# A change to a kernel

A Trainium2 kernel in Tile for eight cores. Each change is traced through the code before it is run; then its result is given, and at the end why.

## The inputs

From the reference program:

~~~python
D_MODEL = 1024
BATCH = 1
SEQ = 1024
DEPTH = 1
D_MIX = D_MODEL
D_A = D_MIX // 2
D_B = D_MIX - D_A
HEAD_DIM = 64
N_GROUPS_A = D_A // HEAD_DIM
N_GROUPS_B = D_B // HEAD_DIM
K_SHORT = 3
K_CONFORMER = 31
K_FFN = 3
D_FF = 2816
D_IN = 3 * D_A + 2 * D_B
RMS_EPS = 1e-6
LN_EPS = 1e-5
kernel_name = "hybrid_shortconv_conformer_convffn_block"
_drawn_inputs = setup_float32
def setup_float32(seed: int = 0) -> dict:
    key = jax.random.key(0)
    ks = jax.random.split(key, 16)
    f32 = jnp.float32
    def nrm(k, shape, scale):
        return jax.random.normal(k, shape, f32) * scale
    return {
        "x": jax.random.normal(ks[0], (BATCH, SEQ, D_MODEL), f32),
        "norm_mix_g": 1.0 + nrm(ks[1], (DEPTH, D_MODEL), 0.05),
        "w_in": nrm(ks[2], (DEPTH, D_MODEL, D_IN), D_MODEL ** -0.5),
        "conv_a_w": nrm(ks[3], (DEPTH, K_SHORT, D_A), K_SHORT ** -0.5),
        "conv_b_w": nrm(ks[4], (DEPTH, K_CONFORMER, D_B), K_CONFORMER ** -0.5),
        "conv_b_b": nrm(ks[5], (DEPTH, D_B), 0.02),
        "ln_b_g": 1.0 + nrm(ks[6], (DEPTH, D_B), 0.05),
        "ln_b_b": nrm(ks[7], (DEPTH, D_B), 0.02),
        "w_out": nrm(ks[8], (DEPTH, D_MIX, D_MODEL), D_MIX ** -0.5),
        "norm_ffn_g": 1.0 + nrm(ks[9], (DEPTH, D_MODEL), 0.05),
        "w_gate": nrm(ks[10], (DEPTH, D_MODEL, D_FF), D_MODEL ** -0.5),
        "w_up": nrm(ks[11], (DEPTH, D_MODEL, D_FF), D_MODEL ** -0.5),
        "conv_ffn_w": nrm(ks[12], (DEPTH, K_FFN, D_FF), K_FFN ** -0.5),
        "w_down": nrm(ks[13], (DEPTH, D_FF, D_MODEL), D_FF ** -0.5),
        "norm_final_g": 1.0 + nrm(ks[14], (D_MODEL,), 0.05),
    }
def setup_float32(seed=0):
    import zlib
    import numpy as np
    out = dict(_drawn_inputs(seed))
    spreads = {}
    factors = {'conv_b_b': 4.19, 'ln_b_b': 7.642}
    for name, (base, spread) in spreads.items():
        noise = np.random.default_rng([zlib.crc32(name.encode()), seed]).standard_normal(out[name].shape)
        drawn = base * np.exp(spread * noise) if base else spread * noise
        out[name] = __import__('jax').numpy.asarray(drawn.astype(out[name].dtype))
    for name, factor in factors.items():
        out[name] = (out[name] * factor).astype(out[name].dtype)
    return out
def setup_inputs():
    return {k: jnp.asarray(v).astype(jnp.bfloat16) for k, v in setup_float32(0).items()}
~~~

## The kernel

This version passes the check below. Lines that stand in the diff are not repeated here, as marked.

~~~python
import concourse.bass as bass
from concourse import mybir
from concourse.libnrt import (
    TRN2_NUM_CORES_PER_NODE as NODE,
    PhysicalAddress,
    get_dma_mask_from_physical,
    logical_to_physical_core_id,
)
from concourse.kernels.custom_comms.operand import DstId, remote_transfer
BF = mybir.dt.bfloat16
F32 = mybir.dt.float32
ACT = mybir.ActivationFunctionType
ALU = mybir.AluOpType
S, D, DFF = 1024, 1024, 2816
HALO = 16
NT = 288
XP = 96
# ... lines 18 to 23 stand in the diff
        "conv_b_w": (None, None, "hbm"),
        "conv_b_b": (None, "hbm"),
        "w_gate": (None, None, "hbm"),
        "w_up": (None, None, "hbm"),
        "conv_ffn_w": (None, None, "hbm"),
        "w_down": (None, "hbm", None),
    }
def _phys(arm, r):
    lg = arm.logical - arm.logical % 8 + r
    return logical_to_physical_core_id(lg, arm.node_id_4 & 1, trn_type="TRN2")
def _split_engines(src, dsts, per):
    taken, masks = 0, []
    for d in dsts:
        free = get_dma_mask_from_physical(src, d) & ~taken
        mine = [e for e in range(16) if free >> e & 1][:per]
        assert len(mine) == per
        m = sum(1 << e for e in mine)
        taken |= m
        masks.append(m)
    return masks
def kernel(tc, ins, outs):
# ... lines 45 to 50 stand in the diff
        tc.tile_pool(name="wts", bufs=1) as wts,
        tc.tile_pool(name="act", bufs=1) as act,
# ... lines 53 to 58 stand in the diff
        xt = [act.tile([XP, D], BF, name=f"xt{j}") for j in range(3)]
        xo = act.tile([65, 2, D], BF, name="xo")
        wi = {s: wts.tile([128, KD, 256], BF, name=f"wi{s}") for s in range(5)}
        wo = wts.tile([128, 8, D], BF, name="wo")
        FC = [(0, 4), (4, 8), (8, 11)]
# ... lines 64 to 88 stand in the diff
        V.memset(onb[:], 1.0)
        onl = cst.tile([128, 128], BF, name="onl")
# ... lines 91 to 245 stand in the diff
                A.activation(th[:], gt[:], ACT.Tanh, scale=0.5)
                pv_ = proj(SEG_V, i)
                vr = wrk2.tile([128, NT], BF, name="vr")
                V.scalar_tensor_tensor(vr[:], pv_[:], 0.5, R[:], ALU.mult, ALU.mult)
                u = act.tile([128, NT + 4], BF, name=f"u{i}")
# ... lines 251 to 266 stand in the diff
                        PE.matmul(pu[32 * s:32 * s + 32, :], idb[:, 32 * g:32 * g + 32], U[i][:, s:s + NW],
                                  start=True, stop=True, tile_position=(0, 32 * s), skip_group_check=True)
                    if g % 2 == 0:
# ... lines 270 to 335 stand in the diff
                return XM[dt // 3][:, dt % 3, :]
            for dt in range(8):
# ... lines 338 to 367 stand in the diff
                    (m,) = _split_engines(me, [pp], 16)
# ... lines 369 to 447 stand in the diff
~~~

## The check

Each version is built for the chip and then run in the instruction-level simulator with its race detector on. The run must end, and the outputs must be finite and agree with the reference within bounds. A version can fail by a data race, a semaphore race, a deadlock, NaN or inf, wrong values, a read of memory that it has not written, or a refusal by the build. The simulator fills memory that was never written with NaN and refuses most reads of bytes that still belong to an earlier tile. Tile gives a tile its slot at its first write; tiles of one tag take their slots in the order in which the code first writes them, while other ready work may be reordered; a deadlock over slots is found when the kernel is built. The race detector takes semaphore waits and drains, with what follows from them, as order. Queue order serves between TensorE's matmuls and transposes, except in the row-tile case below; on another engine it does not order a compute instruction's write after an earlier compute instruction's read, whatever the distance. It also counts as data races, when nothing orders them, two engines on one PSUM bank and 32-partition quadrant, reads included; two matmuls from different row tiles of one tiling mode into one bank and quadrant; and two Pool instructions in which different Q7 cores both read or both write the same 16 partitions, the cores being counted from each operand's start partition. A wait on an engine's compute instruction covers its earlier compute instructions. Most reads of SBUF or PSUM bytes last written under another tensor's name are refused, padding included.

## Change 1, to the kernel above

~~~diff
--- before.py
+++ after.py
@@ -18,6 +18,7 @@
 NB = 130
 NF = 11
 KD = D // 128
+DQ = D // 4
 def input_shard_spec():
     return {
         "conv_a_w": (None, None, "hbm"),
@@ -45,6 +46,7 @@
     nc = tc.nc
     out = outs[0]
     PE, V, A, G, SP = nc.tensor, nc.vector, nc.scalar, nc.gpsimd, nc.sync
+    ET = mybir.EngineType
     I = {k: v for k, v in ins.items()}
     with (
         tc.tile_pool(name="cst", bufs=1) as cst,
@@ -53,6 +55,7 @@
         tc.tile_pool(name="wrk", bufs=3) as wrk,
         tc.tile_pool(name="wrk2", bufs=2) as wrk2,
         tc.psum_pool(name="psb", bufs=8) as psb,
+        tc.manual_schedule(engines={ET.SP, ET.PE, ET.Pool}),
     ):
         def bank(shape, dt=F32):
             return psb.tile(shape, dt, name="bank", tag="bank")
@@ -64,25 +67,27 @@
         wg = [wts.tile([128, KD, (b - a) * 128], BF, name=f"wg{a}") for a, b in FC]
         wu = [wts.tile([128, KD, (b - a) * 128], BF, name=f"wu{a}") for a, b in FC]
         wd = [wts.tile([128, (b - a), D], BF, name=f"wd{a}") for a, b in FC]
-        NV = 65
-        vrow = cst.tile([NV, 128], BF, name="vrow")
+        NVA, NVB = 16, 49
+        vrA = cst.tile([NVA, 128], BF, name="vrA")
+        vrB = cst.tile([NVB, 128], BF, name="vrB")
         cw = cst.tile([32, 256], BF, name="cw")
-        gfin = cst.tile([128, D], BF, name="gfin")
+        gfin = cst.tile([128, DQ], BF, name="gfin")
         mask = cst.tile([128, NB], F32, name="mask")
         zero_d = nc.inline_tensor(__import__("numpy").zeros((128, 1), dtype="float32"), name="zcol")
         A.preload_act_table_set("silu_and_others")
+        wz = cst.tile([128, 512], BF, name="wz")
+        V.memset(wz[:], 0.0)
         V.memset(xt[0][0:HALO, :], 0.0)
         V.memset(xt[2][64:XP, :], 0.0)
-        V.memset(xo[0:1, 0, :], 0.0)
-        V.memset(xo[64:65, 1, :], 0.0)
-        V.memset(cw[:], 0.0)
-        V.memset(mask[:], 1.0)
         idf = cst.tile([128, 128], F32, name="idf")
         G.memset(idf[:], 1.0)
         G.affine_select(out=idf[:], in_=idf[:], pattern=[[-1, 128]], compare_op=ALU.is_equal,
                         fill=0.0, base=0, channel_multiplier=1)
+        G.memset(xo[0:1, 0, :].bitcast(F32), 0.0)
+        G.memset(xo[64:65, 1, :].bitcast(F32), 0.0)
         idb = cst.tile([128, 128], BF, name="idb")
         V.tensor_copy(idb[:], idf[:])
+        V.memset(cw[:], 0.0)
         onf = cst.tile([128, 128], F32, name="onf")
         V.memset(onf[:], 1.0)
         onb = cst.tile([128, 128], BF, name="onb")
@@ -91,155 +96,130 @@
         V.memset(onl[:], 1.0 / 512)
         nhalf = cst.tile([128, 4], F32, name="nhalf")
         V.memset(nhalf[:], -0.5)
+        epl = cst.tile([1, 65], F32, name="epl")
+        V.memset(epl[:], 512 * 1e-5)
+        V.memset(mask[:], 1.0)
         w_in = I["w_in"][0].rearrange("(k p) (s h c) -> s h p k c", p=128, s=5, h=2)
-        w_out = I["w_out"][0].rearrange("(ab h j p) d -> ab h p j d", ab=2, h=2, j=2, p=128)
+        w_out = I["w_out"][0].rearrange("(b j p) d -> b p j d", b=4, p=128)
         x = I["x"][0]
         SEG_H, SEG_BG, SEG_CG, SEG_V, SEG_G = range(5)
-        def rows(vec, n):
-            return vec.rearrange("(o n) -> o n", n=n)
-        off = {}
-        o = 0
-        def vload(name, src, n):
-            nonlocal o
-            A.dma_start(out=vrow[o:o + n, :], in_=src)
-            off[name] = o
-            o += n
-        vload("gm", rows(I["norm_mix_g"][0], 128), 8)
-        vload("gf", rows(I["norm_ffn_g"][0], 128), 8)
-        for t in range(3):
-            vload(f"ca{t}", rows(I["conv_a_w"][0][t], 128), 2)
-        vload("cbb", rows(I["conv_b_b"][0], 128), 2)
-        for t in range(3):
-            vload(f"cf{t}", rows(I["conv_ffn_w"][0][t], 128), NF)
+        for arm in tc.SwitchCoreId([ET.SP], n=NODE):
+            r = arm.logical % 8
+            base = 256 * (r // 2) - HALO
+            for j in (1, 0, 2):
+                lo, hi = base + XP * j, base + XP * (j + 1)
+                a, b = max(lo, 0), min(hi, S)
+                SP.dma_start(out=xt[j][a - lo:b - lo, :], in_=x[a:b, :])
+        def rows(vec):
+            return vec.rearrange("(o n) -> o n", n=128)
+        def rows2(mat):
+            return mat.rearrange("t (o n) -> (t o) n", n=128)
+        A.dma_start(out=vrA[0:8, :], in_=rows(I["norm_mix_g"][0]))
         A.dma_start(out=cw[0:31, :], in_=I["conv_b_w"][0])
-        off["lg"], off["lb"] = o, o + 4
-        with tc.manual_schedule(engines={mybir.EngineType.SP}):
-            for arm in tc.SwitchCoreId([mybir.EngineType.SP], n=NODE):
-                r = arm.logical % 8
-                q, h = r // 2, r % 2
-                base = 256 * q - HALO
-                for j in range(3):
-                    lo, hi = base + XP * j, base + XP * (j + 1)
-                    a, b = max(lo, 0), min(hi, S)
-                    SP.dma_start(out=xt[j][a - lo:b - lo, :], in_=x[a:b, :])
-                lg = I["ln_b_g"][0].rearrange("(h j p) -> h j p", h=2, p=128)
-                lb = I["ln_b_b"][0].rearrange("(h j p) -> h j p", h=2, p=128)
-                for hh in range(2):
-                    src = h if hh == 0 else 1 - h
-                    SP.dma_start(out=vrow[off["lg"] + 2 * hh:off["lg"] + 2 * hh + 2, :], in_=lg[src])
-                    SP.dma_start(out=vrow[off["lb"] + 2 * hh:off["lb"] + 2 * hh + 2, :], in_=lb[src])
-                for s in (SEG_G, SEG_V, SEG_CG, SEG_H, SEG_BG):
-                    SP.dma_start(out=wi[s][:], in_=w_in[s, h])
-                b0 = 256 * q + 128 * h - 1
-                for a in range(2):
-                    lo = b0 + 65 * a
-                    c, d = max(lo, 0), min(lo + 65, S)
-                    SP.dma_start(out=xo[c - lo:d - lo, a, :], in_=x[c:d, :])
-                if r == 0:
-                    SP.dma_start(out=mask[:, 0:1], in_=zero_d[:])
-                if r == 7:
-                    SP.dma_start(out=mask[:, NB - 1:NB], in_=zero_d[:])
-                for ab in range(2):
-                    for hh in range(2):
-                        src = h if hh == 0 else 1 - h
-                        SP.dma_start(out=wo[:, ab * 4 + hh * 2:ab * 4 + hh * 2 + 2, :], in_=w_out[ab, src])
-            wgs = I["w_gate"][0].rearrange("(k p) c -> p k c", p=128)
-            wus = I["w_up"][0].rearrange("(k p) c -> p k c", p=128)
-            wds = I["w_down"][0].rearrange("(f p) d -> p f d", p=128)
-            for c, (a, b) in enumerate(FC):
-                SP.dma_start(out=wg[c][:], in_=wgs[:, :, a * 128:b * 128])
-                SP.dma_start(out=wu[c][:], in_=wus[:, :, a * 128:b * 128])
-            for c, (a, b) in enumerate(FC):
-                SP.dma_start(out=wd[c][:], in_=wds[:, a:b, :])
-            SP.dma_start(out=gfin[:], in_=I["norm_final_g"][:].partition_broadcast(128))
+        A.dma_start(out=vrA[8:14, :], in_=rows2(I["conv_a_w"][0]))
+        A.dma_start(out=vrA[14:16, :], in_=rows(I["conv_b_b"][0]))
+        for arm in tc.SwitchCoreId([ET.SP], n=NODE):
+            r = arm.logical % 8
+            q, h = r // 2, r % 2
+            for s in (SEG_G, SEG_V, SEG_H, SEG_CG, SEG_BG):
+                SP.dma_start(out=wi[s][:], in_=w_in[s, h])
+            b0 = 256 * q + 128 * h - 1
+            for a in range(2):
+                lo = b0 + 65 * a
+                c, d = max(lo, 0), min(lo + 65, S)
+                SP.dma_start(out=xo[c - lo:d - lo, a, :], in_=x[c:d, :])
+            if r == 0:
+                SP.dma_start(out=mask[:, 0:1], in_=zero_d[:])
+            if r == 7:
+                SP.dma_start(out=mask[:, NB - 1:NB], in_=zero_d[:])
+        offB = {"gf": 0, "lg": 8, "lb": 12, "cf0": 16, "cf1": 16 + NF, "cf2": 16 + 2 * NF}
+        SP.dma_start(out=vrB[8:12, :], in_=rows(I["ln_b_g"][0]))
+        SP.dma_start(out=vrB[12:16, :], in_=rows(I["ln_b_b"][0]))
+        SP.dma_start(out=vrB[0:8, :], in_=rows(I["norm_ffn_g"][0]))
+        SP.dma_start(out=vrB[16:49, :], in_=rows2(I["conv_ffn_w"][0]))
+        for b in (2, 3, 0, 1):
+            SP.dma_start(out=wo[:, 2 * b:2 * b + 2, :], in_=w_out[b])
+        wgs = I["w_gate"][0].rearrange("(k p) c -> p k c", p=128)
+        wus = I["w_up"][0].rearrange("(k p) c -> p k c", p=128)
+        wds = I["w_down"][0].rearrange("(f p) d -> p f d", p=128)
+        for c, (a, b) in enumerate(FC):
+            SP.dma_start(out=wg[c][:], in_=wgs[:, :, a * 128:b * 128])
+            SP.dma_start(out=wu[c][:], in_=wus[:, :, a * 128:b * 128])
+        for c, (a, b) in enumerate(FC):
+            SP.dma_start(out=wd[c][:], in_=wds[:, a:b, :])
+        for s in range(4):
+            SP.dma_start(out=gfin[32 * s:32 * s + 32, :],
+                         in_=I["norm_final_g"][DQ * s:DQ * s + DQ].partition_broadcast(32))
         CV = act.tile([128, 4, NB], BF, name="CV")
         YA = act.tile([128, 4, NB], BF, name="YA")
         HP = act.tile([128, KD, NB], BF, name="HP")
-        DR = act.tile([128, D], BF, name="DR")
-        res = act.tile([128, 2, 8, 512], BF, name="res")
-        G.memset(res[:].rearrange("p a b c -> p (a b c)").bitcast(F32), 0.0)
+        DR = act.tile([128, 2, 512], BF, name="DR")
+        res = act.tile([128, 4, 8, DQ], BF, name="res")
         with tc.collective(replica_groups=[list(range(8))],
-                           shared_outs=[CV[:], YA[:], HP[:], DR[:], res[:]], sems=6) as cc:
-            s_cv, s_ya, s_h, s_d, s_f0, s_f1 = cc.sems
-            pv = bank([128, 128], BF)
-            PE.transpose(pv[:, :NV], vrow[:], idb[:NV, :NV])
-            vec = cst.tile([128, NV], F32, name="vec")
-            V.tensor_copy(vec[:], pv[:, :NV])
-            def col(name, i):
-                return vec[:, off[name] + i:off[name] + i + 1]
+                           shared_outs=[CV[:], YA[:], HP[:], DR[:], res[:]], sems=9) as cc:
+            s_cv, s_ya, s_h, s_d0, s_d1, *s_f = cc.sems
+            pz = bank([128, 512])
+            for _ in range(7):
+                PE.matmul(pz[:], wz[:, 0:128], wz[:], start=True, stop=True, skip_group_check=True)
+            pv = bank([128, NVA], BF)
+            PE.transpose(pv[:], vrA[:], idb[:NVA, :NVA])
+            vA = cst.tile([128, NVA], F32, name="vA")
+            V.tensor_copy(vA[:], pv[:])
             xT = act.tile([128, KD, NT], BF, name="xT")
             ssq = act.tile([XP, 3], F32, name="ssq")
-            for j in range(3):
+            junk = act.tile([128, D], BF, name="junk")
+            pw = None
+            for n, j in enumerate((1, 0, 2)):
                 pt = bank([128, KD, XP], BF)
                 for k in range(KD):
                     PE.transpose(pt[:, k, :], xt[j][:, k * 128:(k + 1) * 128], idb[:XP, :XP])
                 V.tensor_tensor(xT[:, :, XP * j:XP * (j + 1)], pt[:],
-                                vec[:, off["gm"]:off["gm"] + 8].unsqueeze(2).to_broadcast([128, KD, XP]),
-                                ALU.mult)
-                junk = act.tile([128, D], BF, name="junk", tag="junk")
+                                vA[:, 0:8].unsqueeze(2).to_broadcast([128, KD, XP]), ALU.mult)
                 A.activation(junk[:XP, :], xt[j][:], ACT.Square, accum_out=ssq[:, j:j + 1])
+                if n == 0:
+                    pw = bank([128, 8, 8])
+                    for g in range(8):
+                        for s in range(4):
+                            PE.matmul(pw[32 * s:32 * s + 32, g, :], cw[:, 32 * g:32 * g + 32],
+                                      idb[0:32, s:s + 29:4], start=True, stop=True,
+                                      tile_position=(0, 32 * s), skip_group_check=True)
             ms = act.tile([XP, 3], F32, name="ms")
             V.tensor_scalar(ms[:], ssq[:], 1.0 / D, 1e-6, ALU.mult, ALU.add)
             rs = act.tile([XP, 3], F32, name="rs")
             G.tensor_tensor(rs[:], ms[:], nhalf[:XP, :3], ALU.pow)
-            pr = bank([128, NT])
-            for j in range(3):
-                dg = wrk2.tile([XP, XP], F32, name="dg")
-                V.tensor_scalar_mul(dg[:], idf[:XP, :XP], rs[:, j:j + 1])
-                PE.matmul(pr[:, XP * j:XP * (j + 1)], onf[:XP, :], dg[:], start=True, stop=True)
-            R = act.tile([128, NT], F32, name="R")
-            V.tensor_copy(R[:], pr[:])
-            R2 = act.tile([128, NT], F32, name="R2")
-            G.tensor_tensor(R2[:], R[:], R[:], ALU.mult)
-            pw = bank([128, 8, 8])
-            for g in range(8):
-                for s in range(4):
-                    PE.matmul(pw[32 * s:32 * s + 32, g, :], cw[:, 32 * g:32 * g + 32],
-                              idb[0:32, s:s + 29:4], start=True, stop=True, tile_position=(0, 32 * s),
-                              skip_group_check=True)
             m32 = cst.tile([128, 32], F32, name="m32")
             V.tensor_reduce(m32[:], idf[:].rearrange("p (j c) -> p c j", c=32), mybir.AxisListType.X, ALU.add)
             wst = cst.tile([128, 64], F32, name="wst")
-            V.tensor_copy(wst[:], pw[:].rearrange("p g k -> p (g k)"))
+            A.copy(wst[:], pw[:].rearrange("p g k -> p (g k)"))
             W4 = cst.tile([128, 64, 32], BF, name="W4")
-            G.tensor_tensor(W4[:], wst[:].unsqueeze(2).to_broadcast([128, 64, 32]),
-                            m32[:].unsqueeze(1).to_broadcast([128, 64, 32]), ALU.mult)
-            def token_rstd(nm, parts, scale, eps):
-                n = len(parts)
-                pc = bank([65, n, 2])
-                for m, (src, ch) in enumerate(parts):
-                    for a in range(2):
-                        for j in range(ch):
-                            PE.matmul(pc[:, m, a:a + 1], src[:, j, 65 * a:65 * a + 65], onb[:, 0:1],
-                                      start=(j == 0), stop=(j == ch - 1), skip_group_check=True)
-                ve = act.tile([65, 2], F32, name=f"ve_{nm}")
-                if n == 1:
-                    V.tensor_scalar(ve[:], pc[:, 0, :], scale, eps, ALU.mult, ALU.add)
-                else:
-                    mc = act.tile([65, 2], F32, name=f"mc_{nm}")
-                    V.tensor_scalar_mul(mc[:], pc[:, 0, :], scale)
-                    m2 = act.tile([65, 2], F32, name=f"m2_{nm}")
-                    V.tensor_tensor(m2[:], mc[:], mc[:], ALU.mult)
-                    vv = act.tile([65, 2], F32, name=f"vv_{nm}")
-                    V.scalar_tensor_tensor(vv[:], pc[:, 1, :], scale, m2[:], ALU.mult, ALU.subtract)
-                    V.tensor_scalar(ve[:], vv[:], 0.0, eps, ALU.max, ALU.add)
-                rc = act.tile([65, 2], F32, name=f"rc_{nm}")
-                G.tensor_tensor(rc[:], ve[:], nhalf[:65, 0:2], ALU.pow)
-                pb = bank([128, NB])
-                for a in range(2):
-                    dg = act.tile([65, 65], F32, name=f"dg_{nm}{a}")
-                    V.tensor_scalar_mul(dg[:], idf[:65, :65], rc[:, a:a + 1])
-                    PE.matmul(pb[:, 65 * a:65 * a + 65], onf[:65, :], dg[:], start=True, stop=True)
-                return pb
-            def proj(seg, i, lo=0, hi=NT):
+            for i in range(2):
+                G.tensor_tensor(W4[:, 32 * i:32 * i + 32, :],
+                                wst[:, 32 * i:32 * i + 32].unsqueeze(2).to_broadcast([128, 32, 32]),
+                                m32[:].unsqueeze(1).to_broadcast([128, 32, 32]), ALU.mult)
+            def proj(seg, i, lo=0, hi=NT, mid=None):
                 p = bank([128, NT])
                 for k in range(KD):
                     PE.matmul(p[:, lo:hi], wi[seg][:, k, 128 * i:128 * (i + 1)], xT[:, k, lo:hi],
                               start=(k == 0), stop=(k == KD - 1))
+                    if mid and k == 3:
+                        mid()
                 return p
+            NW = 286
+            u4 = act.tile([128, 8, NW], BF, name="u4")
+            Yt = act.tile([128, 4, 258], BF, name="Yt")
+            R = act.tile([128, NT], F32, name="R")
+            R2 = act.tile([128, NT], F32, name="R2")
             U = []
-            for i in range(2):
+            def gated(i):
                 pg = proj(SEG_G, i)
+                if i == 0:
+                    pr = bank([128, NT])
+                    for j in range(3):
+                        dg = wrk2.tile([XP, XP], F32, name="dg")
+                        V.tensor_scalar_mul(dg[:], idf[:XP, :XP], rs[:, j:j + 1])
+                        PE.matmul(pr[:, XP * j:XP * (j + 1)], onf[:XP, :], dg[:], start=True, stop=True)
+                    V.tensor_copy(R[:], pr[:])
+                    G.tensor_tensor(R2[:], R[:], R[:], ALU.mult)
                 gt = wrk2.tile([128, NT], BF, name="gt")
                 V.tensor_tensor(gt[:], pg[:], R[:], ALU.mult)
                 th = wrk2.tile([128, NT], BF, name="th")
@@ -251,16 +231,7 @@
                 G.memset(u[:, NT:], 0.0)
                 V.scalar_tensor_tensor(u[:, :NT], th[:], 1.0, vr[:], ALU.add, ALU.mult)
                 U.append(u)
-            Yt = act.tile([128, 4, 258], BF, name="Yt")
-            CA = []
-            for i in range(2):
-                pc = proj(SEG_CG, i, 14, 274)
-                ca = wrk2.tile([128, 260], F32, name="ca")
-                V.tensor_tensor(ca[:], pc[:, 14:274], R2[:, 14:274], ALU.mult)
-                CA.append(ca)
-            NW = 286
-            u4 = act.tile([128, 8, NW], BF, name="u4")
-            for i in range(2):
+            def replicate(i):
                 for g in range(4):
                     pu = bank([128, NW])
                     for s in range(4):
@@ -270,66 +241,111 @@
                         A.copy(u4[:, 4 * i + g, :], pu[:])
                     else:
                         V.tensor_copy(u4[:, 4 * i + g, :], pu[:])
-            CC = []
-            for i in range(2):
-                ph = proj(SEG_H, i, 14, 274)
-                ch = wrk2.tile([128, 260], BF, name="ch")
-                V.tensor_tensor(ch[:], ph[:, 14:274], CA[i][:], ALU.mult)
-                CC.append(ch)
-            for i in range(2):
+            def conv_b(i):
                 pc = bank([128, 258])
                 for k in range(8):
                     for g in range(4):
                         PE.matmul(pc[32 * g:32 * g + 32, :], W4[:, (4 * i + g) * 8 + k, :],
                                   u4[:, 4 * i + g, 4 * k:4 * k + 258], start=(k == 0), stop=(k == 7),
                                   tile_position=(0, 32 * g), skip_group_check=True)
-                A.activation(Yt[:, 2 + i, :], pc[:], ACT.Identity, bias=col("cbb", i))
+                A.activation(Yt[:, 2 + i, :], pc[:], ACT.Identity, bias=vA[:, 14 + i:15 + i])
             def pair_send(idx, dst, sem):
-                for arm in tc.SwitchCoreId([mybir.EngineType.Pool], n=NODE):
+                for arm in tc.SwitchCoreId([ET.Pool], n=NODE):
                     r = arm.logical % 8
                     h = r % 2
                     me, pa = _phys(arm, r), _phys(arm, r ^ 1)
                     masks = _split_engines(me, [me, me, pa, pa], 4)
                     tr = []
                     for t, (m, d) in enumerate(zip(masks, (me, me, pa, pa))):
-                        own = t < 2
                         a = PhysicalAddress.from_phys(d)
-                        blk = h if own else 1 - h
+                        blk = h if t < 2 else 1 - h
                         j = t % 2
                         tr.append(remote_transfer(
                             dst_ids=[DstId(rid=a.rid, pnc=a.pnc)], dma_engine_mask=m, remote_sem=sem.sem,
                             src=Yt[:, idx + j, 128 * blk:128 * blk + NB],
-                            dst=dst[:, (0 if own else 2) + j, :]))
+                            dst=dst[:, 2 * h + j, :]))
                     cc.remote_dma_fused(tr)
                 cc.wait_inc(sem, 16, acquire=[dst[:]])
+            C4 = [None, None]
+            HH = [None, None]
+            def a_h(i):
+                ph = proj(SEG_H, i, 14, 274)
+                hh = wrk2.tile([128, 260], F32, name="hh")
+                V.tensor_tensor(hh[:], ph[:, 14:274], R2[:, 14:274], ALU.mult)
+                HH[i] = hh
+            def a_cg(i, mid=None):
+                pc = proj(SEG_CG, i, 14, 274, mid)
+                ch = wrk2.tile([128, 260], BF, name="ch")
+                V.tensor_tensor(ch[:], pc[:, 14:274], HH[i][:], ALU.mult)
+                c1 = wrk2.tile([128, 258], F32, name="c1", tag="cx")
+                A.activation(c1[:], ch[:, 0:258], ACT.Copy, scale=vA[:, 8 + i:9 + i])
+                c2 = wrk2.tile([128, 258], F32, name="c2", tag="cy")
+                V.scalar_tensor_tensor(c2[:], ch[:, 1:259], vA[:, 10 + i:11 + i], c1[:], ALU.mult, ALU.add)
+                c3 = wrk2.tile([128, 258], F32, name="c3", tag="cx")
+                V.scalar_tensor_tensor(c3[:], ch[:, 2:260], vA[:, 12 + i:13 + i], c2[:], ALU.mult, ALU.add)
+                c4 = wrk2.tile([128, 258], F32, name="c4")
+                G.tensor_tensor(c4[:], c3[:], R[:, 15:273], ALU.mult)
+                C4[i] = c4
+            def a_bg(i):
+                pb = proj(SEG_BG, i, 15, 273)
+                V.tensor_tensor(Yt[:, i, :], pb[:, 15:273], C4[i][:], ALU.mult)
+            def col_sums(pc, m, src, ch, extra=None):
+                for a in range(2):
+                    for j in range(ch):
+                        PE.matmul(pc[:, m, a:a + 1], src[:, j, 65 * a:65 * a + 65], onb[:, 0:1],
+                                  start=(j == 0), stop=(j == ch - 1 and not extra), skip_group_check=True)
+                    if extra:
+                        PE.matmul(pc[:, m, a:a + 1], extra[:], onf[0:1, 0:1], start=False, stop=True,
+                                  skip_group_check=True)
+            def to_all(rc, nm):
+                pb = bank([128, NB])
+                for a in range(2):
+                    dg = act.tile([65, 65], F32, name=f"dg_{nm}{a}")
+                    V.tensor_scalar_mul(dg[:], idf[:65, :65], rc[:, a:a + 1])
+                    PE.matmul(pb[:, 65 * a:65 * a + 65], onf[:65, :], dg[:], start=True, stop=True)
+                return pb
+            gated(0)
+            gated(1)
+            replicate(0)
+            a_h(0)
+            replicate(1)
+            conv_b(0)
+            conv_b(1)
             pair_send(2, CV, s_cv)
-            for i in range(2):
-                c1 = wrk2.tile([128, 258], F32, name="c1", tag="cx")
-                V.tensor_scalar_mul(c1[:], CC[i][:, 0:258], col("ca0", i))
-                c2 = wrk2.tile([128, 258], F32, name="c2", tag="cy")
-                V.scalar_tensor_tensor(c2[:], CC[i][:, 1:259], col("ca1", i), c1[:], ALU.mult, ALU.add)
-                c3 = wrk2.tile([128, 258], F32, name="c3", tag="cx")
-                V.scalar_tensor_tensor(c3[:], CC[i][:, 2:260], col("ca2", i), c2[:], ALU.mult, ALU.add)
-                c4 = wrk2.tile([128, 258], F32, name="c4", tag="cy")
-                G.tensor_tensor(c4[:], c3[:], R[:, 15:273], ALU.mult)
-                pb = proj(SEG_BG, i, 15, 273)
-                V.tensor_tensor(Yt[:, i, :], pb[:, 15:273], c4[:], ALU.mult)
-            pair_send(0, YA, s_ya)
+            a_cg(0)
+            a_h(1)
             sq = act.tile([128, 4, NB], BF, name="sq")
             A.activation(sq[:], CV[:], ACT.Square)
+            pcl = bank([65, 2, 2])
             pst = bank([128, NB])
-            for j in range(4):
-                PE.matmul(pst[:], onl[:], CV[:, j, :], start=(j == 0), stop=(j == 3))
-            lr = token_rstd("ln", [(CV, 4), (sq, 4)], 1.0 / 512, 1e-5)
-            mu = act.tile([128, NB], F32, name="mu")
-            V.tensor_copy(mu[:], pst[:])
+            rcl = act.tile([65, 2], F32, name="rcl")
             cen = act.tile([128, 4, NB], BF, name="cen")
-            V.tensor_tensor(cen[:], CV[:], mu[:].unsqueeze(1).to_broadcast([128, 4, NB]), ALU.subtract)
-            nrm = act.tile([128, 4, NB], BF, name="nrm")
-            V.tensor_tensor(nrm[:], cen[:], lr[:].unsqueeze(1).to_broadcast([128, 4, NB]), ALU.mult)
-            YB = act.tile([128, 4, NB], BF, name="YB")
-            for j in range(4):
-                A.activation(YB[:, j, :], nrm[:, j, :], ACT.Silu, bias=col("lb", j), scale=col("lg", j))
+            def ln_stats():
+                col_sums(pcl, 0, CV, 4)
+                col_sums(pcl, 1, sq, 4, epl)
+                for j in range(4):
+                    PE.matmul(pst[:], onl[:], CV[:, j, :], start=(j == 0), stop=(j == 3), skip_group_check=True)
+                m2 = act.tile([65, 2], F32, name="m2")
+                A.activation(m2[:], pcl[:, 0, :], ACT.Square, scale=1.0 / 512)
+                ve = act.tile([65, 2], F32, name="ve")
+                V.scalar_tensor_tensor(ve[:], pcl[:, 1, :], 1.0 / 512, m2[:], ALU.mult, ALU.subtract)
+                vx = act.tile([65, 2], F32, name="vx")
+                V.tensor_scalar_max(vx[:], ve[:], 1e-5)
+                G.tensor_tensor(rcl[:], vx[:], nhalf[:65, 0:2], ALU.pow)
+                mu = act.tile([128, NB], F32, name="mu")
+                A.copy(mu[:], pst[:])
+                V.tensor_tensor(cen[:], CV[:], mu[:].unsqueeze(1).to_broadcast([128, 4, NB]), ALU.subtract)
+            a_cg(1, ln_stats)
+            a_bg(0)
+            a_bg(1)
+            pair_send(0, YA, s_ya)
+            pvb = bank([128, NVB], BF)
+            PE.transpose(pvb[:], vrB[:], idb[:NVB, :NVB])
+            vB = cst.tile([128, NVB], F32, name="vB")
+            V.tensor_copy(vB[:], pvb[:])
+            def colB(name, i):
+                return vB[:, offB[name] + i:offB[name] + i + 1]
+            lr = to_all(rcl, "ln")
             DT = [(0, 3), (3, 6), (6, 8)]
             XM = [bank([128, b - a, NB]) for a, b in DT]
             def xm(dt):
@@ -338,30 +354,80 @@
                 for a in range(2):
                     PE.matmul(xm(dt)[:, 65 * a:65 * a + 65], xo[:, a, dt * 128:(dt + 1) * 128], idb[:65, :65],
                               start=(dt % 3 == 0 and a == 0), stop=False, skip_group_check=True)
-            for c in range(8):
+            nrm = act.tile([128, 4, NB], BF, name="nrm")
+            YB = act.tile([128, 4, NB], BF, name="YB")
+            for j in range(0, 4, 2):
+                V.tensor_tensor(nrm[:, j:j + 2, :], cen[:, j:j + 2, :],
+                                lr[:].unsqueeze(1).to_broadcast([128, 2, NB]), ALU.mult)
+            for j in range(4):
+                A.activation(YB[:, j, :], nrm[:, j, :], ACT.Silu, bias=colB("lb", j), scale=colB("lg", j))
                 for dt in range(8):
-                    y = YA[:, c, :] if c < 4 else YB[:, c - 4, :]
-                    PE.matmul(xm(dt), wo[:, c, dt * 128:(dt + 1) * 128], y, start=False, stop=(c == 7),
+                    PE.matmul(xm(dt), wo[:, 4 + j, dt * 128:(dt + 1) * 128], YB[:, j, :], start=False, stop=False,
                               skip_group_check=True)
             hT = act.tile([128, KD, NB], BF, name="hT")
             hs = act.tile([128, KD, NB], BF, name="hs")
             xr = act.tile([128, KD, NB], BF, name="xr")
             for b, (a, e) in enumerate(DT):
+                for j in range(4):
+                    for dt in range(a, e):
+                        PE.matmul(xm(dt), wo[:, j, dt * 128:(dt + 1) * 128], YA[:, j, :], start=False,
+                                  stop=(j == 3), skip_group_check=True)
                 V.tensor_tensor(hT[:, a:e, :], XM[b][:],
-                                vec[:, off["gf"] + a:off["gf"] + e].unsqueeze(2).to_broadcast([128, e - a, NB]),
-                                ALU.mult)
+                                vB[:, a:e].unsqueeze(2).to_broadcast([128, e - a, NB]), ALU.mult)
                 A.activation(hs[:, a:e, :], XM[b][:], ACT.Square)
             for b, (a, e) in enumerate(DT):
                 A.copy(xr[:, a:e, :], XM[b][:])
-            rf = token_rstd("ffn", [(hs, KD)], 1.0 / D, 1e-6)
+            ST = [act.tile([128, NF, 128], BF, name=f"st{b}") for b in range(2)]
             RF = act.tile([128, NB], F32, name="RF")
+            def chunk(f):
+                c = 0 if f < 4 else 1 if f < 8 else 2
+                return c, (f - FC[c][0]) * 128
+            def unit_mm(blk, f):
+                H = hT if blk == 0 else HP
+                c, fo = chunk(f)
+                p = bank([128, NB + 128])
+                for k in range(KD):
+                    PE.matmul(p[:, :NB], wg[c][:, k, fo:fo + 128], H[:, k, :], start=(k == 0), stop=(k == KD - 1),
+                              skip_group_check=True)
+                for k in range(KD):
+                    PE.matmul(p[:, NB:], wu[c][:, k, fo:fo + 128], H[:, k, 1:129], start=(k == 0),
+                              stop=(k == KD - 1), skip_group_check=True)
+                return p
+            def unit_el(blk, f, p):
+                if blk == 0:
+                    gs = wrk.tile([128, NB], BF, name="gs")
+                    V.tensor_tensor(gs[:], p[:, :NB], RF[:], ALU.mult)
+                else:
+                    gs = p
+                t1 = wrk.tile([128, 128], F32, name="t1")
+                A.activation(t1[:], gs[:, 1:129], ACT.Copy, scale=colB("cf1", f))
+                t2 = wrk.tile([128, 128], F32, name="t2")
+                V.scalar_tensor_tensor(t2[:], gs[:, 0:128], colB("cf0", f), t1[:], ALU.mult, ALU.add)
+                t3 = wrk.tile([128, 128], F32, name="t3")
+                V.scalar_tensor_tensor(t3[:], gs[:, 2:130], colB("cf2", f), t2[:], ALU.mult, ALU.add)
+                si = wrk.tile([128, 128], BF, name="si")
+                A.activation(si[:], t3[:], ACT.Silu)
+                if blk == 0:
+                    sr = wrk.tile([128, 128], BF, name="sr")
+                    G.tensor_tensor(sr[:], si[:], RF[:, 1:129], ALU.mult)
+                    si = sr
+                V.tensor_tensor(ST[blk][:, f, :], p[:, NB:], si[:], ALU.mult)
+            pend = [unit_mm(0, 0), unit_mm(0, 1)]
+            pcf = bank([65, 1, 2])
+            col_sums(pcf, 0, hs, KD)
+            vf = act.tile([65, 2], F32, name="vf")
+            V.tensor_scalar(vf[:], pcf[:, 0, :], 1.0 / D, 1e-6, ALU.mult, ALU.add)
+            rcf = act.tile([65, 2], F32, name="rcf")
+            G.tensor_tensor(rcf[:], vf[:], nhalf[:65, 0:2], ALU.pow)
+            pend += [unit_mm(0, 2), unit_mm(0, 3)]
+            rf = to_all(rcf, "ffn")
             V.tensor_tensor(RF[:], rf[:], mask[:], ALU.mult)
             hN = act.tile([128, KD, NB], BF, name="hN")
             for k in range(0, KD, 4):
                 G.tensor_tensor(hN[:, k:k + 4, :], hT[:, k:k + 4, :],
                                 RF[:].unsqueeze(1).to_broadcast([128, 4, NB]), ALU.mult)
             def partner_send(dst, src, sem):
-                for arm in tc.SwitchCoreId([mybir.EngineType.Pool], n=NODE):
+                for arm in tc.SwitchCoreId([ET.Pool], n=NODE):
                     r = arm.logical % 8
                     me, pp = _phys(arm, r), _phys(arm, r ^ 1)
                     a = PhysicalAddress.from_phys(pp)
@@ -369,79 +435,81 @@
                     cc.remote_dma(dst, src, remote_sem=sem, pid=a.pnc, routing_id=a.rid, dma_engine_mask=m)
                 cc.wait_inc(sem, 16, acquire=[dst])
             partner_send(HP[:], hN[:], s_h)
-            ST = [act.tile([128, NF, 128], BF, name=f"st{b}") for b in range(2)]
-            for blk in range(2):
-                H = hT if blk == 0 else HP
+            for f in range(NF):
+                unit_el(0, f, pend[f])
+                if f + 4 < NF:
+                    pend.append(unit_mm(0, f + 4))
+            for f in range(NF):
+                unit_el(1, f, unit_mm(1, f))
+            dp = act.tile([128, 2, 512], BF, name="dp")
+            for half, sem in ((0, s_d0), (1, s_d1)):
+                p = bank([128, 512])
                 for f in range(NF):
-                    c = 0 if f < 4 else 1 if f < 8 else 2
-                    fo = (f - FC[c][0]) * 128
-                    pg = bank([128, NB])
-                    for k in range(KD):
-                        PE.matmul(pg[:], wg[c][:, k, fo:fo + 128], H[:, k, :], start=(k == 0), stop=(k == KD - 1))
-                    pu = bank([128, 128])
-                    for k in range(KD):
-                        PE.matmul(pu[:], wu[c][:, k, fo:fo + 128], H[:, k, 1:129], start=(k == 0), stop=(k == KD - 1))
-                    if blk == 0:
-                        gs = wrk.tile([128, NB], BF, name="gs")
-                        V.tensor_tensor(gs[:], pg[:], RF[:], ALU.mult)
-                    else:
-                        gs = pg
-                    t1 = wrk.tile([128, 128], F32, name="t1")
-                    A.activation(t1[:], gs[:, 1:129], ACT.Copy, scale=col("cf1", f))
-                    t2 = wrk.tile([128, 128], F32, name="t2")
-                    V.scalar_tensor_tensor(t2[:], gs[:, 0:128], col("cf0", f), t1[:], ALU.mult, ALU.add)
-                    t3 = wrk.tile([128, 128], F32, name="t3")
-                    V.scalar_tensor_tensor(t3[:], gs[:, 2:130], col("cf2", f), t2[:], ALU.mult, ALU.add)
-                    si = wrk.tile([128, 128], BF, name="si")
-                    A.activation(si[:], t3[:], ACT.Silu)
-                    if blk == 0:
-                        sr = wrk.tile([128, 128], BF, name="sr")
-                        G.tensor_tensor(sr[:], si[:], RF[:, 1:129], ALU.mult)
-                        si = sr
-                    V.tensor_tensor(ST[blk][:, f, :], pu[:], si[:], ALU.mult)
-            def down(ps, st, half, start, stop):
-                for f in range(NF):
-                    c = 0 if f < 4 else 1 if f < 8 else 2
-                    PE.matmul(ps[:], st[:, f, :], wd[c][:, f - FC[c][0], 512 * half:512 * half + 512],
-                              start=(start and f == 0), stop=(stop and f == NF - 1), skip_group_check=True)
-            dp = act.tile([128, D], BF, name="dp")
-            for half in range(2):
-                p = bank([128, 512])
-                down(p, ST[1], half, True, True)
-                A.copy(dp[:, 512 * half:512 * half + 512], p[:])
-            partner_send(DR[:], dp[:], s_d)
-            E = []
-            fs = act.tile([128, 2], F32, name="fs")
-            for half in range(2):
-                p = bank([128, 512])
-                for j in range(4):
-                    PE.matmul(p[:, 128 * j:128 * j + 128], xr[:, 4 * half + j, 1:129], idb[:],
-                              start=(j == 0), stop=False, skip_group_check=True)
-                down(p, ST[0], half, False, False)
-                PE.matmul(p[:], idb[:], DR[:, 512 * half:512 * half + 512], start=False, stop=True,
-                          skip_group_check=True)
-                jk = act.tile([128, D], BF, name="jk", tag="junk")
-                A.activation(jk[:, :512], p[:], ACT.Square, accum_out=fs[:, half:half + 1])
-                E.append(p)
-            fm = act.tile([128, 1], F32, name="fm")
-            V.tensor_tensor(fm[:], fs[:, 0:1], fs[:, 1:2], ALU.add)
-            fe = act.tile([128, 1], F32, name="fe")
-            V.tensor_scalar(fe[:], fm[:], 1.0 / D, 1e-6, ALU.mult, ALU.add)
-            fr = act.tile([128, 1], F32, name="fr")
-            G.tensor_tensor(fr[:], fe[:], nhalf[:, 0:1], ALU.pow)
-            fin = act.tile([128, 2, 512], BF, name="fin")
-            for half, sem in ((0, s_f0), (1, s_f1)):
-                V.scalar_tensor_tensor(fin[:, half, :], E[half][:], fr[:], gfin[:, 512 * half:512 * half + 512],
-                                       ALU.mult, ALU.mult)
-                for arm in tc.SwitchCoreId([mybir.EngineType.Pool], n=NODE):
+                    c, fo = chunk(f)
+                    PE.matmul(p[:], ST[1][:, f, :], wd[c][:, fo // 128, 512 * half:512 * half + 512],
+                              start=(f == 0), stop=(f == NF - 1), skip_group_check=True)
+                A.copy(dp[:, half, 0:256], p[:, 0:256])
+                V.tensor_copy(dp[:, half, 256:512], p[:, 256:512])
+                partner_send(DR[:, half, :], dp[:, half, :], sem)
+            Qm = cst.tile([128, 4, 32], F32, name="Qm")
+            V.tensor_copy(Qm[:], m32[:].unsqueeze(1).to_broadcast([128, 4, 32]))
+            fin = act.tile([128, 4, DQ], BF, name="fin")
+            fs = act.tile([128, 4], F32, name="fs")
+            E = [bank([128, DQ]) for _ in range(4)]
+            drf = DR[:].rearrange("p a b -> p (a b)")
+            def own(p, fa, fb):
+                t0 = 32 * p
+                if fa == 0:
+                    for j in range(2):
+                        for s in range(4):
+                            PE.matmul(E[p][32 * s:32 * s + 32, 128 * j:128 * j + 128],
+                                      xr[:, 2 * s + j, 1 + t0:33 + t0], idb[:], start=(j == 0), stop=False,
+                                      tile_position=(0, 32 * s), skip_group_check=True)
+                for f in range(fa, fb):
+                    c, fo = chunk(f)
+                    for s in range(4):
+                        PE.matmul(E[p][32 * s:32 * s + 32, :], ST[0][:, f, t0:t0 + 32],
+                                  wd[c][:, fo // 128, DQ * s:DQ * s + DQ], start=False, stop=False,
+                                  tile_position=(0, 32 * s), skip_group_check=True)
+            def received(p):
+                for s in range(4):
+                    PE.matmul(E[p][32 * s:32 * s + 32, :], idb[:, 32 * p:32 * p + 32], drf[:, DQ * s:DQ * s + DQ],
+                              start=False, stop=True, tile_position=(0, 32 * s), skip_group_check=True)
+                jk = wrk2.tile([128, DQ], BF, name="jk")
+                A.activation(jk[:], E[p][:], ACT.Square, accum_out=fs[:, p:p + 1])
+            def finish(p):
+                pq = bank([128, 1])
+                PE.matmul(pq[:], Qm[:].rearrange("p a b -> p (a b)"), fs[:, p:p + 1], start=True, stop=True)
+                fe = wrk2.tile([128, 1], F32, name="fe")
+                V.tensor_scalar(fe[:], pq[:], 1.0 / D, 1e-6, ALU.mult, ALU.add)
+                fr = wrk2.tile([128, 1], F32, name="fr")
+                G.tensor_tensor(fr[:], fe[:], nhalf[:, 0:1], ALU.pow)
+                V.scalar_tensor_tensor(fin[:, p, :], E[p][:], fr[:], gfin[:], ALU.mult, ALU.mult)
+                for arm in tc.SwitchCoreId([ET.Pool], n=NODE):
                     r = arm.logical % 8
                     me, zz = _phys(arm, r), _phys(arm, 0)
                     a = PhysicalAddress.from_phys(zz)
                     m = get_dma_mask_from_physical(me, zz)
-                    cc.remote_dma(res[:, half, r, :], fin[:, half, :], remote_sem=sem, pid=a.pnc,
+                    cc.remote_dma(res[:, p, r, :], fin[:, p, :], remote_sem=s_f[p], pid=a.pnc,
                                   routing_id=a.rid, dma_engine_mask=m)
                     if r == 0:
                         n = sum(bin(get_dma_mask_from_physical(_phys(arm, i), zz)).count("1") for i in range(8))
-                        cc.wait_inc(sem, n, acquire=[res[:, half]])
-                ov = out[0].rearrange("(r p) (v d) -> p v r d", p=128, v=2)
-                (SP if half == 0 else A).dma_start(out=ov[:, half], in_=res[:, half])
+                        cc.wait_inc(s_f[p], n, acquire=[res[:, p]])
+                ov = out[0].rearrange("(r v t) (s c) -> v s t r c", v=4, t=32, c=DQ)
+                for arm in tc.SwitchCoreId([ET.SP], n=NODE):
+                    if arm.logical % 8 == 0:
+                        for s in range(4):
+                            SP.dma_start(out=ov[p, s], in_=res[32 * s:32 * s + 32, p])
+            own(0, 0, NF)
+            own(1, 0, 4)
+            received(0)
+            own(1, 4, NF)
+            received(1)
+            finish(0)
+            own(2, 0, NF)
+            received(2)
+            finish(1)
+            own(3, 0, NF)
+            received(3)
+            finish(2)
+            finish(3)
~~~

### Trace

1. Hunks in order.
 - `DQ`=256 and `ET` are added.
 - `manual_schedule` now covers SP, PE and Pool for the whole kernel.
 - `vrow` splits into `vrA` (16 rows) and `vrB` (49); `gfin` shrinks to [128,256]; `wz` is new.
 - The two `xo` edge memsets move from V to G; `epl` is new; the `cw` and `mask` memsets move.
 - Loads are reordered; `w_out` and the LN vectors take natural channel order.
 - `DR`, `res` and the semaphores (6 to 9) change, and the `res` memset goes.
 - The PE stream is reordered: `gated`, `a_h`, `a_cg(mid)`, `ln_stats`, `unit_mm`.
 - The tail is rebuilt as four 32-token pieces, `E[0..3]`, with `Qm`, and output from core 0 only.

2. Vectors. `vrA` holds 8 rows of gain, 6 of `conv_a_w` (row 8+2t+i) and 2 of bias. The reads `vA[:, 8+i]`, `10+i`, `12+i` and `14+i` match. `vrB` holds 8+4+4+33=49 rows, and `cf1` at 27 and `cf2` at 38 match t-major order. All rows are written before each transpose. An odd count of 49 spills a zero half-word into the tile's own bank, which no one reads.

3. Channel order. Each sender with parity h writes `dst[:, 2 * h + j, :]` on itself and on its partner, so `CV` and `YA` are natural on both cores. `ln_b_g` is loaded naturally, and `wo` block b holds rows 256b to 256b+255. `YB[j]` uses `wo[4+j]` and `YA[j]` uses `wo[j]`. This agrees.

4. LN statistics. `epl` adds 512e-5 to the sum of squares; scaled by 1/512 it gives +1e-5, and `m2` is subtracted. Groups in `pcl` run one after another. Each start clears bits over the bank and quadrants, not data, as the Trainium skill's PSUM page states, so finished sums stay. `proj` interrupted at k=3 keeps its own bank.

5. Bank slots with PE in program order. Could a bank wait for a reader that needs later PE work? The first eight are `pz, pv, pt1, pw, pt0, pt2, pg, pr`; the ninth takes `pz` or `pv`, freed by finished work. Around the FFN: three XM banks, units 0 and 1, `pcf`, units 2 and 3 make eight. `rf` is the ninth and can take an XM bank freed by `hT`, `hs` and `xr`, none of which needs `rf`. Unit 4 needs unit 0 released, whose `unit_el` needs `RF`, already written from `rf`. In the tail, at most four E and four `pq` are live. No cycle.

6. Pool in program order. The CV wait follows its send, as do those for YA, HP and DR; the partner's matching send needs none of this core's later work. Core 0's `s_f[p]` wait needs only sends that precede any dependence on core 0. The sems 5+4=9 unpack. No hang.

7. Tail values. `own`: quadrant s gets xr chunks 2s and 2s+1; the start at j=0 clears that quadrant and j=1 overwrites clear bits. At p=3 the slice is 97:129 of 130. `received` selects row 32p+t. `Qm[k,m]`=1 where k%32==m%32, so `pq` sums four feature quarters. `gfin` rows 32s carry gains 256s onward. `ov[p, s]` is [32,8,256], as is its source. Values agree. Only core 0 reads `res`, after its wait, so the removed memset leaves no unwritten read.

8. Two engines on one bank: `A.copy(dp[:, half, 0:256], ...)` and `V.tensor_copy` read one `p`. Tile serializes same-bank pairs of two engines within a tensor, so this closes.

9. Space, in bytes with padding to 32: weights 104448, act about 74528, cst about 10496, wrk2 14912, wrk 7008. The sum is 211392 against about 212800 (about 208 KiB). It is tight but fits.

10. The moved memsets. Neighbours on Pool: `G.affine_select(out=idf[:], ...)` on 128 partitions, `G.memset(xo[0:1, 0, :]...)`, `G.memset(xo[64:65, 1, :]...)`, then `G.tensor_tensor(rs[:], ...)` on 96 partitions. Counted from the start partition, `affine_select` writes partitions 64–79 with core 4, while the memset starting at 64 writes partition 64 with core 0. Do different cores then write the same 16 partitions with nothing between? The tiles differ, `idf` against `xo`, so there is no data dependence from which a wait would follow. The Trainium skill's GPSIMD page says consecutive Pool instructions are no barrier between cores, and that a core starts the next instruction when its own share is done.

11. Is a wait inherited? Neither `xo` memset reads anything produced elsewhere; each is the first write of its bytes. `V.tensor_copy(idb[:], idf[:])` waits on `affine_select`, but on V, and nothing returns from V before the `xo` memset. Manual order on Pool fixes the issue order only. The later side: `rs` waits for `ms` on V, whose chain through `idb` covers `affine_select` but not the `xo` memset behind it; the `xo` memset is awaited by the SP load of `xo`, which does not lead back to `rs`. So the second pair also lacks a printed order. The old lines did both memsets on V, so the old Pool operands printed all start at partition 0.

12. Weighing. Values, slots, semaphores and space hold. The riskiest access is the Pool memset at partition 64 beside the full-width `affine_select`: by the check's rule on Q7 cores it is a data race, and no printed line orders it. The remaining doubt is whether the builder places a wait between the two by itself. The forecast is a data race early in the run.

Verdict before the run: it fails with a data race (chance of passing: 42 in 100).

### Result

The version passed the check.

## Why change 1 passed

A near version read memory that it had not written, or went out of bounds:

~~~text
concourse.bass_interp.WorkerFailure: Worker process crashed during simulation: 1 (exit code 1)
Worker 1 raised RuntimeError: Attempt to read data for sbuf tensor xo_117 (id: 9) accessed memory that's partially uninitialized
~~~

From that version to this one:

~~~diff
--- before.py
+++ after.py
@@ -84,4 +84,6 @@
         G.affine_select(out=idf[:], in_=idf[:], pattern=[[-1, 128]], compare_op=ALU.is_equal,
                         fill=0.0, base=0, channel_multiplier=1)
+        G.memset(xo[0:1, 0, :].bitcast(F32), 0.0)
+        G.memset(xo[64:65, 1, :].bitcast(F32), 0.0)
         idb = cst.tile([128, 128], BF, name="idb")
         V.tensor_copy(idb[:], idf[:])
~~~

The place most easily broken is the edge rows of `xo`. Take q, h = r // 2, r % 2 and `b0 = 256 * q + 128 * h - 1`. On core r=0, b0 is -1, so for a=0 the load starts at row 0 and `xo[c - lo:d - lo, a, :]` covers rows 1 to 64: row 0 is never loaded. On r=7, b0 is 895; for a=1, lo is 960 and the end is clipped to 1024, so rows 0 to 63 are loaded and row 64 is not. The matmul on `xo[:, a, dt * 128:(dt + 1) * 128]` reads all 65 rows.

`G.memset(xo[0:1, 0, :].bitcast(F32), 0.0)` and its twin on `xo[64:65, 1, :]` supply exactly those rows. Each covers 1024 BF elements as 512 F32 words, the same bytes under the same name. On other cores the loads rewrite them, and Tile tracks that write after write.

The near version lacks only these two lines, and its message names `xo_117` as "partially uninitialized". Which `r` its Worker 1 simulates is not printed; by the loads above only r=0 and r=7 lack a row. The rule is the checker's: a matmul like this one may not read memory never written.

The pass also shows that the detector reported no race for the two memsets beside `affine_select`. Whether the builder placed a wait there, or the detector found the pair ordered otherwise, is not printed.

The trace in hindsight. Steps 10 to 12 went wrong. Step 10's core count is right: `affine_select` serves partitions 64–79 with core 4, and the memset on `xo[64:65, 1, :]` with core 0. Step 10 also took the lack of a data dependence between `idf` and `xo` to mean that no wait would follow, and step 11 looked for an order only in the printed lines. Tile generates the semaphores, and its ordering of Pool pairs does not stand in the printed code, so step 12's "no printed line orders it" could not carry the finding; the question should have stayed open. Step 12 named this doubt and still forecast the race.

No step computed which `xo` rows the clipped loads leave out. With r=0 and r=7, `max(lo, 0)` and `min(lo + 65, S)` show that the moved memsets alone fill them. Step 10 treated those memsets only as a hazard.

Recounted, step 9's space sum of 211392 bytes stands, as do the bank counts in step 5. Step 5's claim that unit 4 needs unit 0 released is false: with units 0 to 3 and `rf` holding five banks, unit 4 can take one that `XM` or `pcf` has left, so the finding of no cycle stands all the more. Step 6 reached "No hang" on a false ground: core 1's sends into `res` do depend on core 0, through `CV`, `YA`, `HP` and `DR`. Core 0 issues those sends before it needs `res`, and `cc.wait_inc` by default holds no engine, so core 0's later accesses of `res` wait for the count and those sends do not. The pass does not settle the core hazard on the chip.

To carry over. When an edge memset is moved beside clipped loads, compute the unloaded rows on the first and last core and match them to the memset. When it moves to Pool with a nonzero start partition, count the Q7 cores, but do not infer from differing tile names that the built program has no wait.
